# A change to a kernel

A Trainium2 kernel in raw Bass. Each change is traced through the code before it is run; then its result is given, and at the end why.

## The inputs

From the reference program:

~~~python
D_MODEL = 1024
BATCH = 1
SEQ = 256
DEPTH = 2
GRID_W = 64
CTX_LEN = 256
MLA_HEADS = 8
QK_NOPE = 64
QK_ROPE = 32
V_HEAD = 64
Q_LORA = 384
KV_LORA = 256
CONV_CH = 256
CONV_WIDTH = 31
SC_CH = 256
SC_WIDTH = 3
N_BRANCH = 3
D_FF = int(math.ceil(8 * D_MODEL / 3 / 256)) * 256
N_MOD = 6
ROPE_THETA = 10000.0
EPS = 1e-6
Q_BLOCK = 128
Q_A_END = Q_LORA
KV_A_END = Q_A_END + KV_LORA + QK_ROPE
GLU_END = KV_A_END + 2 * CONV_CH
SC_END = GLU_END + 3 * SC_CH
GATE_END = SC_END + N_BRANCH * D_MODEL
IN_COLS = GATE_END
kernel_name = 'hybrid_mla_conformer_shortconv_dit'
_drawn_inputs = setup_inputs
def setup_inputs(seed: int = 0) -> dict:
    key = jax.random.key(seed)
    ks = iter(jax.random.split(key, 32))
    def nrm(shape, scale):
        return jax.random.normal(next(ks), shape, jnp.float32) * scale
    def gain(shape):
        return 1.0 + nrm(shape, 0.02)
    return {
        'x': nrm((BATCH, SEQ, D_MODEL), 1.0),
        'c': nrm((BATCH, D_MODEL), 1.0),
        'ctx': nrm((BATCH, CTX_LEN, D_MODEL), 1.0),
        'c_ctx': nrm((D_MODEL,), 1.0),
        'w_mod': nrm((DEPTH, D_MODEL, N_MOD * D_MODEL), 0.5 * D_MODEL ** -0.5),
        'b_mod': nrm((DEPTH, N_MOD * D_MODEL), 0.01),
        'ln1_g': gain((DEPTH, D_MODEL)),
        'w_in': nrm((DEPTH, D_MODEL, IN_COLS), D_MODEL ** -0.5),
        'q_a_norm_g': gain((DEPTH, Q_LORA)),
        'w_q_b': nrm((DEPTH, Q_LORA, MLA_HEADS * (QK_NOPE + QK_ROPE)), Q_LORA ** -0.5),
        'kv_a_norm_g': gain((DEPTH, KV_LORA)),
        'w_kv_b': nrm((DEPTH, KV_LORA, MLA_HEADS * (QK_NOPE + V_HEAD)), KV_LORA ** -0.5),
        'w_mla_o': nrm((DEPTH, MLA_HEADS * V_HEAD, D_MODEL), (MLA_HEADS * V_HEAD) ** -0.5),
        'conv_dw': nrm((DEPTH, CONV_WIDTH, CONV_CH), CONV_WIDTH ** -0.5),
        'conv_dw_b': nrm((DEPTH, CONV_CH), 0.01),
        'conv_ln_g': gain((DEPTH, CONV_CH)),
        'conv_ln_b': nrm((DEPTH, CONV_CH), 0.01),
        'w_conv_o': nrm((DEPTH, CONV_CH, D_MODEL), CONV_CH ** -0.5),
        'sc_dw': nrm((DEPTH, SC_WIDTH, SC_CH), SC_WIDTH ** -0.5),
        'w_sc_o': nrm((DEPTH, SC_CH, D_MODEL), SC_CH ** -0.5),
        'w_o': nrm((DEPTH, D_MODEL, D_MODEL), D_MODEL ** -0.5),
        'ln2_g': gain((DEPTH, D_MODEL)),
        'w_ff1': nrm((DEPTH, D_MODEL, D_FF), D_MODEL ** -0.5),
        'w_ff3': nrm((DEPTH, D_MODEL, D_FF), D_MODEL ** -0.5),
        'w_ff2': nrm((DEPTH, D_FF, D_MODEL), D_FF ** -0.5),
        'final_g': gain((D_MODEL,)),
    }
def setup_inputs(seed=0):
    import zlib
    import numpy as np
    out = dict(_drawn_inputs(seed))
    spreads = {}
    factors = {'ctx': 4.631,
     'b_mod': 3.288,
     'ln1_g': 5.147,
     'q_a_norm_g': 27.337,
     'w_q_b': 2.718,
     'kv_a_norm_g': 26.359,
     'conv_dw_b': 64.0,
     'conv_ln_g': 200.0,
     'conv_ln_b': 200.0,
     'ln2_g': 21.222,
     'final_g': 23.082}
    for name, (base, spread) in spreads.items():
        noise = np.random.default_rng([zlib.crc32(name.encode()), seed]).standard_normal(out[name].shape)
        drawn = base * np.exp(spread * noise) if base else spread * noise
        out[name] = __import__('jax').numpy.asarray(drawn.astype(out[name].dtype))
    for name, factor in factors.items():
        out[name] = (out[name] * factor).astype(out[name].dtype)
    return out
~~~

## The kernel

This version passes the check below. Parts that the changes do not touch are left out, as marked.

~~~python
import math
from contextlib import ExitStack, contextmanager
import concourse.bass as bass
from concourse import mybir
D = 1024
SEQ = 256
DEPTH = 2
HEADS, NOPE, ROPE, VH = 8, 64, 32, 64
QL, KVL = 384, 256
CH = 256
TAPS, SC_TAPS = 31, 3
FF = 2816
GRID_W = 64
EPS = 1e-6
P = 128
DT = D // P
T = 2 * SEQ
KV0 = QL
ROPE0 = KV0 + KVL
GLU0 = ROPE0 + ROPE
SC0 = GLU0 + 2 * CH
GATE0 = SC0 + 3 * CH
# ... lines 23 to 28 stand in the diff
TURN = 16
STEPS = 8
STEP_AFTER = (5, 8, 11, 14)
BRANCH_FOLDS = [10, 11, 18, 19, 22, 23, 26, 27]
FF_VECTORS = [(0, 5, 2), (1, 0, 2), (1, 1, 2), (1, 2, 1), (1, 3, 1), (1, 4, 1), (1, 5, 1)]
FF_FOLDS = [4, 5, 6, 8, 9, 10, 12, 13, 14, *range(16, 63)]
FF_SUMS = [14, 24, 32, 40, 48, 56, 64]
WHOLE = DT - 2
WARMING = 8
BEFORE_STEPS, BEFORE_TILES = 16, 10
BEFORE_LAYER = 3
ROOT_AFTER = 12
LAST_BRANCH, LAST_FF = 39, 67
PARTS = 4
PART = DT // PARTS
LN1, LN2, QG, KVG, CB, LNG, LNB, CDW, SCW = 0, 8, 16, 19, 21, 23, 25, 27, 27 + 2 * TAPS
ROWS = SCW + 2 * SC_TAPS
N_VEC = 9 + 1
CVEC = 0
TAPS_BEFORE = 3
# ... lines 49 to 51 left out
PAIRS = HEADS // 2
# ... lines 53 to 68 left out
class Tally:
    def __init__(self):
        self.n, self.var, self.step = 0, None, 0
    def now(self):
        return self.n if self.var is None else self.var * self.step + self.n
# ... lines 74 to 77 left out
def turns(eng, times, steps):
    before = [(t, t.n, k) for t, k in steps]
    with eng.Fori(0, times) as i:
        for t, _, k in before:
            t.var, t.step = i, k
        yield i
    for t, n, k in before:
        assert t.n - n == k, (t.n - n, k, steps.index((t, k)))
        t.n, t.var, t.step = n + k * times, None, 0
class Tile:
    def __init__(self, bank, done, before, drained):
        self.bank, self.done, self.before, self.drained = bank, done, before, drained
class Place:
    def __init__(self):
        self.chunk, self.tiles, self.operand, self.unit, self.duo, self.square, self.added, self.heads, self.gates, self.mod = (Tally() for _ in range(10))
        self.turn = self.layers = self.fours = 0
        self.uses = [Tally() for _ in range(4)]
        self.ring = 0
# ... lines 96 to 102 left out
        before = self.uses[b].now()
        return Tile(b, self.tiles.next(), before, self.uses[b].next())
    @contextmanager
    def loop(self, eng, times, chunks=0, tiles=0, operands=0, units=0, duos=0, squares=0, heads=0, gates=0, mods=0, extra=()):
        self.ring = 0
        steps = [(self.chunk, chunks), (self.tiles, tiles), (self.operand, operands),
                 (self.unit, units), (self.duo, duos), (self.square, squares), (self.heads, heads), (self.gates, gates), (self.mod, mods), *extra]
        steps += [(u, (tiles - b + 3) // 4 if tiles > b else 0) for b, u in enumerate(self.uses)]
        assert times > 1 and chunks % SLOTS == 0
        with turns(eng, times, steps) as i:
            yield i
        self.ring = 0
def build(nc, x, c, ctx_in, c_ctx, w_mod, b_mod, ln1_g, w_in, q_a_norm_g, w_q_b, kv_a_norm_g,
          w_kv_b, w_mla_o, conv_dw, conv_dw_b, conv_ln_g, conv_ln_b, w_conv_o, sc_dw, w_sc_o,
          w_o, ln2_g, w_ff1, w_ff3, w_ff2, final_g, rope, out):
    F32, F32R = mybir.dt.float32, mybir.dt.float32r
    ACT, ALU, AX = mybir.ActivationFunctionType, mybir.AluOpType, mybir.AxisListType
    stack = ExitStack()
    with stack:
        def sb(name, shape, dt=F32):
            return stack.enter_context(nc.sbuf_tensor(name, shape, dt))
# ... lines 124 to 130 stand in the diff
        Hlo = sb("Hlo", [P, DT, T], F32R)
        G = sb("G", [P, DT, T])
        Uhi = sb("Uhi", [P, 9, T], F32R)
        Ulo = sb("Ulo", [P, 9, T], F32R)
        QT, CT0, AT0, CO0, SO0 = 0, 3, 5, 0, 2
        ATT = sb("ATT", [P, 7 * T])
        Qb = ATT[:, 0:2 * T].rearrange("p (h n) -> p h n", h=2)
        Kb = ATT[:, 2 * T:4 * T].rearrange("p (h n) -> p h n", h=2)
        PTs = ATT[:, 4 * T:6 * T].rearrange("p (h n) -> p h n", h=2)
        ROW = ATT[:, 6 * T:7 * T]
        PR = sb("PR", [P, 2, T])
        KR = PR[NOPE:NOPE + ROPE, 0, :]
        SWAP = [r ^ 8 for r in range(ROPE)]
        PAD = TAPS // 2
        U = sb("U", [P, 2, 2, SEQ + 2 * PAD])
        ACC = sb("ACC", [P, 2, T])
        C = sb("C", [P, 2, 2, SEQ + 2])
        BG = sb("BG", [P, 2, T])
        V = sb("V", [P, 4, HEADS * VH])
        SQ, TG = V[:, 0:2, :], V[:, 2:4, :]
        SUM = sb("SUM", [P, T])
        ROOT = sb("ROOT", [P, T])
        RT = sb("RT", [P, 4])
        LINES = sb("LINES", [P, 2, D])
        GATE_ROW, GAIN_ROW = LINES[:, 0, :], LINES[:, 1, :]
        RSTD = sb("RSTD", [P, T])
        Z = sb("Z", [P, 2, T])
        TAB = sb("TAB", [P, 2, T])
        COS, SIN = TAB[:, 0, :], TAB[:, 1, :]
        IDN = sb("IDN", [P, P])
        ONES = sb("ONES", [P, P])
        ROWSEL = sb("ROWSEL", [P, 64])
        PAR = sb("PAR", [P, 4, P])
        XS = PAR[:, 3, P // 2:P // 2 + 12].rearrange("p (a n) -> p a n", a=3)
        MOD = sb("MOD", [P, DEPTH, NMOD * DT, 2])
        AV = sb("AV", [P, DT, 2])
        CTH = sb("CTH", [P, 16])
        CS = sb("CS", [P, 2, DT])
        CV = sb("CV", [P, DT, 32])
        WARM = sb("WARM", [P, 8])
        NM = sb("NM", [P, 2])
        RS = sb("RS", [P, 2])
        RR = sb("RR", [P, 2])
# ... lines 174 to 192 left out
                         U[:, :, :, :].rearrange("p a b n -> p (a b n)"), C[:, :, :, :].rearrange("p a b n -> p (a b n)"))
                return space[k // 2][:, k % 2 * T:(k % 2 + 1) * T]
            return ATT[:, k * T:(k + 1) * T] if k < 6 else PR[:, k - 6, :]
        banks = [stack.enter_context(nc.psum_tensor(f"bank{b}", [P, T], F32)) for b in range(4)]
        S = [stack.enter_context(nc.psum_tensor(f"scores{b}", [P, T], F32)) for b in range(2)]
        PT = stack.enter_context(nc.psum_tensor("probsT", [P, T], F32))
        PV = stack.enter_context(nc.psum_tensor("attended", [P, T], F32))
        BY_TOKEN = [(S[0], S[1]), (PT, PV)]
        XT = G[:, 0:4, :]
        def channel_block(i, j):
            return 2 * (i % 2) + j
        def down_order():
            return [(0, (18, 19)), (1, (18, 19)), (2, (18, 19)), (0, (20, 21)), (1, (20, 21)), (2, (20, 21)), (3, (18, 19, 20, 21))]
        x_in = [sem("x_in"), sem("ctx_in")]
        x_squared = sem("x_squared")
        x_diag = sem("x_diag")
        x_spread = sem("x_spread")
        x_norm = sem("x_norm")
        shared_in = sem("shared_in")
# ... lines 212 to 221 stand in the diff
        first_in = [[sem(f"first_in{p}{e}") for e in range(DT // 2)] for p in range(PARTS)]
        first_used = sem("first_used")
        table_in = sem("table_in")
        mod_used = sem("mod_used")
        branch_in = [sem(f"branch_in{b}") for b in range(2)]
        branch_used = sem("branch_used")
        summed = sem("summed")
        selector = sem("selector")
        mod_rows = sem("mod_rows")
        mod_cols = sem("mod_cols")
        mod_done = sem("mod_done")
        tile_done = sem("tile_done")
        drained = [sem(f"drained{b}") for b in range(4)]
        sq_done = sem("sq_done")
        sq_summed = sem("sq_summed")
        root_done = sem("root_done")
        z_done = sem("z_done")
        op_hi = sem("op_hi")
        op_lo = sem("op_lo")
# ... lines 241 to 249 left out
        gate_tanh = sem("gate_tanh")
        out_ready = sem("out_ready")
        pool_step = sem("pool_step")
        conv_sq = sem("conv_sq")
        conv_v = sem("conv_v")
        conv_t = sem("conv_t")
        conv_s = sem("conv_s")
        q_ready = sem("q_ready")
        cond_tanh = sem("cond_tanh")
        cond_done = sem("cond_done")
        conv_a = sem("conv_a")
        fin_z = sem("fin_z")
        fin_root = sem("fin_root")
        rows_in = sem("rows_in")
        x_turned = sem("x_turned")
        x_kept = sem("x_kept")
        y_done = sem("y_done")
        fin_sq = sem("fin_sq")
        fin_sum = sem("fin_sum")
        fin_gain = sem("fin_gain")
# ... lines 270 to 302 stand in the diff
            if kind == "fours":
                at.fours += 1
# ... lines 305 to 311 stand in the diff
        def split_lo(eng, mine, at, kind):
# ... lines 313 to 319 stand in the diff
        def merged(k):
            return (Uhi[:, SO0 + k, :], Ulo[:, SO0 + k, :]) if k < DT - 1 else (Hhi[:, k, :], Hlo[:, k, :])
        NS = [2, 1]
        half = [slice(s * SEQ, (s + 1) * SEQ) for s in range(2)]
        def z_part(i):
            return Z[:, i // 2 % 2, half[i % 2]]
        def by_stream(ap, l):
            return ap.rearrange("p (s n) -> p s n", s=2)[:, 0:NS[l], :]
        def duos_of(l):
            return [(s * SEQ + q * P, 2 * s, 4 - 2 * s) for s in range(NS[l]) for q in range(2)]
        def stat_root(l, k):
            return k + 1 + (1 if l == 0 and k == 4 else 2 if l else 0) + 5 * l
# ... lines 332 to 347 stand in the diff
                if n >= MSLOTS:
                    sp.wait_ge(mod_used, n - MSLOTS + 1)
                sp.dma_start(mod_slot(m, stage),
                             w_mod[l][k * P:(k + 1) * P, v * D:(v + 1) * D]).then_inc(
                                 mod_in[m], 16)
                at.mod.next()
            def mod_branch(k):
                if k >= 2:
                    sp.wait_ge(branch_used, k - 1)
                sp.dma_start(branch_slot(k % 2), w_mod[0][k * P:(k + 1) * P, 4 * D:5 * D]).then_inc(
                    branch_in[k % 2], 16)
            def project(l, n):
                cols = [KV0, KV0 + CW, GLU0 + CH, ROPE0, 0, CW, 2 * CW, GLU0 + CH + CW]
                cols += [c0 + j * CW for c0 in (GLU0, SC0 + CH, SC0 + 2 * CH, SC0) for j in range(2)]
                load(w_in[l], 0, DT, cols[n], ROPE if cols[n] == ROPE0 else CW)
            sp.dma_start(G[:, 0:4, :].rearrange("p (t h) n -> p t (h n)", t=2),
                         x[0].rearrange("(t p) d -> p t d", p=P)).then_inc(x_in[0], 16)
            sp.dma_start(G[:, 4:8, :].rearrange("p (t h) n -> p t (h n)", t=2),
                         ctx_in[0].rearrange("(t p) d -> p t d", p=P)).then_inc(x_in[1], 16)
            for row, v in ((CVEC, c[0]), (CVEC + DT, c_ctx)):
                sp.dma_start(PST[row:row + DT, 0, 3 * P:4 * P],
# ... lines 369 to 371 left out
            for part in range(PARTS):
                if part == 2:
                    sp.wait_ge(x_squared, 4)
                    sp.wait_ge(tile_done, 2 * DT)
                if part == 3:
                    sp.wait_ge(first_used, 1)
                for k in range(DT):
                    sp.dma_start(first_slot(part, k).rearrange("p (s n) -> p s n", s=2),
                                 w_mod[0][k * P:(k + 1) * P, 0:2 * D].rearrange("p (s n) -> p s n", s=2)[
                                     :, :, part * PART * P:(part + 1) * PART * P]).then_inc(first_in[part][k // 2], 16)
                if part == 0:
                    project(0, AHEAD)
            sp.dma_start(TAB[:, :, :], rope).then_inc(table_in, 16)
            for l in range(DEPTH):
                wi = w_in[l]
                for n in range(16):
                    if l or n > AHEAD:
                        project(l, n)
                    if l == 0 and n >= 7:
                        if n == 7:
                            sp.wait_ge(first_used, PARTS)
                        ahead_of = {7: 4, 8: 6, 9: 8, 10: 10, 11: 12, 14: 14, 15: 16}
# ... lines 394 to 415 stand in the diff
                def gate(p, j):
                    load(wi, 0, DT, p * (2 * CW) + (GATE0 + j * CW), CW)
                keys(0)
                queries(0)
                values()
                for p in range(PAIRS - 1):
                    gate(p, 0)
                    keys(p + 1)
                    queries(p + 1)
                    gate(p, 1)
                for j in range(2):
                    gate(PAIRS - 1, j)
                for j in range(4):
                    load(w_mla_o[l], 0, 4, j * 2 * CW, 2 * CW)
                if l:
                    sp.dma_start(GAIN_ROW, final_g.partition_broadcast(P)).then_inc(rows_in, 16)
                if l == 0:
                    sp.wait_ge(pv_done, len(duos_of(0)) * PAIRS)
                sent = 0
                def loaded():
                    nonlocal sent
                    if l:
                        return
                    for k in range(STEPS):
                        if sent == (BRANCH_FOLDS[0] if k < 2 else min(BRANCH_FOLDS[k - 2] + 7, LAST_BRANCH)):
                            mod_branch(k)
                    sent += 1
                def branch(b, w, i, g):
                    for j in range(2):
                        load(wi, 0, DT, i * (4 * CW) + (GATE0 + b * D + (2 * g + j) * CW), CW)
                        loaded()
                    for j in range(2):
                        load(w[l], 0, 2, i * (4 * CW) + (2 * g + j) * CW, CW)
                        loaded()
                if l == 0:
                    for g in range(8):
                        branch(*((2, w_sc_o), (1, w_conv_o))[g // 4], g % 4 // 2, g % 2)
                else:
                    for b, w in ((2, w_sc_o), (1, w_conv_o)):
                        with at.loop(sp, 2, chunks=8) as i:
                            for g in range(2):
                                branch(b, w, i, g)
                for j in range(DT):
                    load(w_o[l], 0, DT, j * CW, CW)
                    loaded()
                if l:
                    for i in range(FF_PAIRS + 1):
                        if i < FF_PAIRS:
                            for w in (w_ff1, w_ff3):
                                for j in range(2):
                                    load(w[l], 0, DT, (2 * i + j) * P, CW)
                        if i:
                            for j in range(2):
                                load(w_ff2[l], (2 * i - 2 + j) * P, 1, 0, D)
                    break
                g0, sent = 0, 0
                def loaded():
                    nonlocal sent
                    if sent == 3:
                        sp.wait_ge(branch_used, STEPS)
                        sp.wait_ge(summed, 1)
                    for n in range(len(FF_FOLDS)):
                        if sent == (3 if n < MSLOTS else min(FF_FOLDS[n - MSLOTS] + 7, LAST_FF)):
                            of, v, _ = FF_VECTORS[n // STEPS]
                            mod(of, v, n % STEPS, "channels")
# ... lines 481 to 496 left out
            for b, h, src, ready, n in ((0, 0, 0, out_scaled, 1), (0, 1, 1, out_scaled, 2),
                                        (1, 0, 4, out_ready, 1), (1, 1, 3, out_scaled, 3)):
                sp.wait_ge(ready, n)
                sp.dma_start(out[0, b * P:(b + 1) * P, h * T:(h + 1) * T], X[:, src, :]).then_inc(stored, 16)
            sp.wait_ge(stored, 64)
        @block.gpsimd
        def _(pool):
            at = Place()
            step = Tally()
            def mark(ins):
                ins.then_inc(pool_step, 1)
                return step.next()
# ... lines 509 to 515 left out
            pool.wait_ge(pool_step, step.now())
# ... lines 517 to 540 left out
            def look(kind="plain"):
                split_lo(pool, 0, at, kind)
            for _ in range(AHEAD):
# ... lines 544 to 548 left out
            for l in range(DEPTH):
# ... lines 550 to 556 left out
                for _ in range(5 if l else 4):
                    step_in()
                at.square.n += 2
                for _ in range(2):
# ... lines 561 to 563 left out
                for _ in range(9):
                    step_in()
                for kind in ["plain", "keys", queries_kind(1)]:
                    look(kind)
                with at.loop(pool, PAIRS - 2, chunks=4):
                    for kind in pair_looks(0):
                        look(kind)
                for p in range(PAIRS - 2, PAIRS):
                    for kind in pair_looks(p):
                        look(kind)
                for kind in ahead(["plain"] * 4, branch_kinds(l)):
                    look(kind)
                with at.loop(pool, 3, chunks=8):
                    for kind in ahead(branch_kinds(l), branch_kinds(l)):
                        look(kind)
                for kind in ahead(branch_kinds(l), ["plain"] * AHEAD):
                    look(kind)
# ... lines 581 to 589 left out
                for g, n in enumerate(FF_GROUPS if l == 0 else []):
                    last = g == len(FF_GROUPS) - 1
                    with at.loop(pool, n // 2, chunks=4):
                        for _ in range(4):
# ... lines 594 to 600 left out
                    else:
                        with at.loop(pool, 2, chunks=4):
                            for _ in range(4):
                                look()
        @block.scalar
        def _(act):
            at = Place()
            def look(kind="plain"):
                split_hi(act, at, kind)
# ... lines 610 to 614 left out
            def square(src, n, i, count):
# ... lines 616 to 620 left out
                act.activation(SQ[:, slot, 0:n], src, ACT.Square).then_inc(sq_done, 1)
                at.square.next()
            def root(n, width):
                t = at.tile()
                act.wait_ge(tile_done, t.done)
                act.activation(ROOT[:, 0:n], banks[t.bank][:, 0:n], ACT.Sqrt, bias=EPS,
                               scale=1.0 / width).then_inc(root_done, 1)
# ... lines 628 to 631 left out
            def mod_row(part=None):
                n = P if part is not None else T if at.turn == PARTS else T // 2
                if at.turn == PARTS:
                    act.wait_ge(mod_used, TURN)
                elif part is None:
# ... lines 637 to 643 left out
            def operand(dst, src, z=True, scale=1.0):
# ... lines 645 to 647 left out
                act.activation(dst, src, ACT.Copy, scale=scale).then_inc(op_hi, 1)
# ... lines 649 to 671 left out
            for _ in range(2 * DT):
# ... lines 673 to 691 left out
            for l in range(DEPTH):
# ... lines 693 to 748 left out
                def keys_out(t):
                    act.wait_ge(tile_done, t.done)
                    for h in range(2):
                        last = act.activation(Kb[0:NOPE, h, :], banks[t.bank][h * NOPE:(h + 1) * NOPE, :], ACT.Copy)
                    last.then_inc(drained[t.bank], 1)
                def queries_out(t):
                    act.wait_ge(tile_done, t.done)
                    act.activation(Qb[0:NOPE, 0, 0:TQ], banks[t.bank][0:NOPE, 0:TQ], ACT.Copy,
                                   scale=SCALE).then_inc(q_nope, 1)
                    act.activation(Qb[0:NOPE, 1, 0:TQ], banks[t.bank][NOPE:2 * NOPE, 0:TQ], ACT.Copy,
# ... lines 759 to 772 left out
                def pair(p):
# ... lines 774 to 799 left out
                    if not last:
                        following = [at.tile() for _ in range(3 if queries_kind(p + 1) == "fours" else 2)]
# ... lines 802 to 820 left out
                for m in range(4):
                    for _ in range(2):
# ... lines 823 to 923 left out
                if l:
                    at.ring = 0
                    ahead_still = iter(range(6 * FF_PAIRS - AHEAD))
                    def unit():
                        if next(ahead_still, None) is not None:
# ... lines 929 to 1008 left out
        def _(dve):
            at = Place()
            step = Tally()
            add, mult, sub = ALU.add, ALU.mult, ALU.subtract
            def mark(ins):
                ins.then_inc(dve_step, 1)
                return step.next()
            def after_all():
                dve.wait_ge(dve_step, step.now())
# ... lines 1018 to 1021 left out
            def look(kind="plain"):
                split_lo(dve, 1, at, kind)
# ... lines 1024 to 1039 left out
            def fold(raw, k, streams, acc, done):
                for s in range(streams):
                    c = CV[:, k, s:s + 1]
                    if k == 0:
                        last = dve.tensor_scalar(acc(s), raw, c, None, mult)
                    else:
                        last = dve.scalar_tensor_tensor(acc(s), raw, c, acc(s), mult, add)
# ... lines 1047 to 1052 left out
            def fold_channels(c):
# ... lines 1054 to 1057 left out
                elif v > 1:
# ... lines 1059 to 1087 left out
            def low(dst, src, hi, scale=None, shift=None):
                dve.wait_ge(op_hi, at.operand.now() + 1)
                if scale is not None:
                    ins = [dve.scalar_tensor_tensor(dst, src, scale, hi.bitcast(F32), mult, sub)]
                elif shift is not None:
                    ins = [dve.scalar_tensor_tensor(dst[:, h], src[:, h], b, hi[:, h].bitcast(F32), add, sub)
                           for h, b in shift]
                else:
                    ins = [dve.tensor_tensor(dst, src, hi.bitcast(F32), sub)]
# ... lines 1097 to 1197 left out
            for l in range(DEPTH):
# ... lines 1199 to 1221 left out
                a, b = Z[0:ROPE, 0, :], Z[0:ROPE, 1, :]
                mark(dve.tensor_copy(a, banks[t.bank][ROPE:2 * ROPE, :]))
                after_all()
                dve.tensor_tensor(b, banks[t.bank][0:ROPE, :], a, add).then_inc(drained[t.bank], 1)
# ... lines 1226 to 1228 left out
                mark(dve.tensor_tensor(b, b, COS[0:ROPE, :], mult))
                mark(dve.tensor_tensor(a, a, SIN[0:ROPE, :], mult))
# ... lines 1231 to 1255 left out
                def tap(w, start):
                    for j in range(2):
                        dve.wait_ge(dve_step, step.now() - 1)
# ... lines 1259 to 1276 left out
                for w in range(SC_TAPS):
                    for j in range(2):
                        wt = PAR[:, l, SCW + 2 * w + j:SCW + 2 * w + j + 1]
                        src, acc = C[:, j, 0:NS[l], w:w + SEQ], by_stream(Z[:, j, :], l)
                        if w == 0:
                            mark(dve.tensor_scalar(acc, src, wt, None, mult))
                        else:
                            dve.wait_ge(dve_step, step.now() - 1)
                            mark(dve.scalar_tensor_tensor(acc, src, wt, acc, mult, add))
                for j in range(2):
# ... lines 1287 to 1289 left out
                    dve.wait_ge(dve_step, step.now() - 1 + j)
# ... lines 1291 to 1306 left out
                def rope_queries(p):
# ... lines 1308 to 1311 left out
                    for h in range(2):
                        i = ROPE * (2 * (p % 2) + h)
                        at.heads.next()
                        dve.tensor_tensor(Qb[NOPE:NOPE + ROPE, h, 0:TQ], Z[i:i + ROPE, 0, 0:TQ], Z[i:i + ROPE, 1, 0:TQ],
# ... lines 1316 to 1321 left out
                for _ in range(4):
# ... lines 1323 to 1326 left out
                def do_taps(n):
                    for _ in range(n):
# ... lines 1329 to 1384 left out
                def look_and_fold(kind="plain"):
                    nonlocal looked
                    look(kind)
# ... lines 1388 to 1413 left out
                def centred():
                    for _ in range(2 if l else 0):
# ... lines 1416 to 1447 left out
                def merged_low(i):
                    for k in (2 * i, 2 * i + 1):
                        hi, lo = merged(k)
                        low(lo[:, 0:TQ], G[:, k, 0:TQ], hi[:, 0:TQ], scale=0.5)
# ... lines 1452 to 1502 left out
                if l:
                    at.ring = 0
                    ahead_still = iter(range(6 * FF_PAIRS - AHEAD))
                    def unit():
                        if next(ahead_still, None) is not None:
# ... lines 1508 to 1596 left out
        def _(pe):
# ... lines 1598 to 1603 left out
            def chunk():
                slot, n = at.chunk.n % SLOTS, at.chunk.n
                if at.chunk.var is None:
                    pe.wait_ge(lo_done[slot], n // SLOTS + 1)
                else:
                    pe.wait_ge(lo_done[slot], at.chunk.var * (at.chunk.step // SLOTS) + (n // SLOTS + 1))
                at.chunk.next()
                return slot
            def split_product(dst, k, terms, ready=None):
                for j in range(k):
                    if ready is not None:
# ... lines 1615 to 1624 left out
            def gemm(slot, width, col, m, k, ops, o0, n, ready=None):
                t = new_tile()
                def terms(j):
                    a = j * width + col
                    hi, lo = ops(o0 + j)
                    return Whi[:, slot, a:a + m], Wlo[:, slot, a:a + m], hi[:, 0:n], lo[:, 0:n]
# ... lines 1631 to 1633 left out
            def tile_of(m, k, ops, o0, n, ready=None, width=None):
                _, last = gemm(chunk(), width or m, 0, m, k, ops, o0, n, ready)
                last.then_inc(tile_done, 1)
            def tiles_together(slots, ns, ready, before={}, inside={}, ops=normed):
                tiles = [new_tile() for _ in slots]
                for j in range(DT + 1):
                    if j in before:
                        before[j]()
                    if j < DT:
                        pe.wait_ge(op_hi, ready + j + 1)
                        for t, slot, n in zip(tiles, slots, ns):
                            w, dst = slice(j * P, (j + 1) * P), banks[t.bank][:, 0:n]
                            pe.matmul(dst, Whi[:, slot, w], ops(j)[0][:, 0:n], start=j == 0, stop=False)
                            pe.matmul(dst, Wlo[:, slot, w], ops(j)[0][:, 0:n], start=False, stop=False)
                    if j in inside:
                        inside[j]()
                    if j:
                        pe.wait_ge(op_lo, ready + j)
                        for t, slot, n in zip(tiles, slots, ns):
                            w, dst = slice((j - 1) * P, j * P), banks[t.bank][:, 0:n]
                            last = pe.matmul(dst, Whi[:, slot, w], ops(j - 1)[1][:, 0:n], start=False, stop=j == DT)
                            if j == DT:
                                last.then_inc(tile_done, 1)
            def half_product(t, slot, k, ops, s, a, b, ready):
                for j in range(a, b):
                    pe.wait_ge(op_lo, ready + j + 1)
                    w, dst = slice(j * P, (j + 1) * P), banks[t.bank][:, half[s]]
                    hi, lo = ops(j)
                    pe.matmul(dst, Whi[:, slot, w], hi[:, half[s]], start=j == 0, stop=False)
                    pe.matmul(dst, Whi[:, slot, w], lo[:, half[s]], start=False, stop=False)
                    last = pe.matmul(dst, Wlo[:, slot, w], hi[:, half[s]], start=False, stop=j == k - 1)
                return last
            def seam_tiles(k, ops, ready):
                slots = [chunk() for _ in range(2)]
# ... lines 1668 to 1685 left out
            def staggered_tiles(ready, context_total, third_whole):
                slots = [chunk() for _ in range(2)]
                tiles = [new_tile() for _ in range(2)]
                def together(s, slots, tiles, between=None):
                    r = ready + s * DT
                    for j in range(DT + 1):
                        if j < DT:
                            pe.wait_ge(op_hi, r + j + 1)
                            for t, slot in zip(tiles, slots):
                                w, dst = slice(j * P, (j + 1) * P), banks[t.bank][:, half[s]]
                                pe.matmul(dst, Whi[:, slot, w], Hhi[:, j, half[s]], start=j == 0, stop=False)
                                pe.matmul(dst, Wlo[:, slot, w], Hhi[:, j, half[s]], start=False, stop=False)
                        if j:
                            pe.wait_ge(op_lo, r + j)
                            for t, slot in zip(tiles, slots):
                                w, dst = slice((j - 1) * P, j * P), banks[t.bank][:, half[s]]
                                last = pe.matmul(dst, Whi[:, slot, w], Hlo[:, j - 1, half[s]], start=False, stop=j == DT)
# ... lines 1703 to 1707 left out
                slots.append(chunk())
# ... lines 1709 to 1716 left out
            def rotation(slot, t, j, ready):
                both = Whi[:, slot, 0:DT * 2 * ROPE].rearrange("p (g n) -> p g n", g=DT)
                dst = banks[t.bank]
                pe.wait_ge(op_lo, ready + j + 1)
                if j == 0:
                    pe.matmul(dst[0:2 * ROPE, :], both[:, j, :], Hhi[:, j, :], start=True, stop=False)
                last = pe.matmul(dst[0:ROPE, :], both[:, j, 0:ROPE], Hlo[:, j, :], start=False, stop=False)
                if j:
                    last = pe.matmul(dst[0:2 * ROPE, :], both[:, j, :], Hhi[:, j, :], start=False, stop=j == DT - 1)
                return last
            def opening(ready):
                slots = [chunk() for _ in range(AHEAD)]
                tiles = [new_tile() for _ in range(AHEAD)]
                def high(j, some=range(AHEAD)):
                    pe.wait_ge(op_hi, ready + j + 1)
                    for q in some:
                        w, dst = slice(j * P, (j + 1) * P), banks[tiles[q].bank][:, :]
                        pe.matmul(dst, Whi[:, slots[q], w], Hhi[:, j, :], start=j == 0, stop=False)
                        pe.matmul(dst, Wlo[:, slots[q], w], Hhi[:, j, :], start=False, stop=False)
                def low(j, some=range(AHEAD)):
                    pe.wait_ge(op_lo, ready + j + 1)
                    for q in some:
                        last = pe.matmul(banks[tiles[q].bank][:, :], Whi[:, slots[q], j * P:(j + 1) * P], Hlo[:, j, :],
# ... lines 1740 to 1747 left out
                slot, t = chunk(), new_tile()
# ... lines 1749 to 1773 left out
            def first_tiles(ns, ready, before={}, inside={}, ops=normed):
                slots = [chunk() for _ in ns]
# ... lines 1776 to 1788 left out
            def mod_step():
                k = at.mod.n // 2
                raw = []
                for _ in range(2):
                    m, n = at.mod.n % MSLOTS, at.mod.n
                    pe.wait_ge(mod_in[m], 16 * (n // MSLOTS + 1))
                    raw.append(mod_slot(m, "projection"))
                    at.mod.next()
                for j in range(4):
                    last = pe.matmul(S[0][32 * j:32 * (j + 1), :], CV[:, k, :],
                                     raw[j // 2][:, (j % 2) * T:(j % 2 + 1) * T], start=k == 0, stop=k == STEPS - 1)
# ... lines 1800 to 1815 left out
            def first_steps(part):
                if part:
                    pe.wait_ge(mod_rows, part)
                for k in range(STEPS):
                    if k % 2 == 0:
                        pe.wait_ge(first_in[part][k // 2], 32)
                    raw = first_slot(part, k)
                    for j in range(4):
                        last = pe.matmul(S[0][32 * j:32 * (j + 1), 0:P], CV[:, k, :], raw[:, j * P:(j + 1) * P],
# ... lines 1825 to 1840 left out
            def down_product(q, slot, u, f):
                b, h = divmod(q, 2)
                tokens, dst, w = slice(b * P, (b + 1) * P), BY_TOKEN[b][h][:, :], slice(h * T, (h + 1) * T)
                pe.matmul(dst, Uhi[:, u, tokens], Whi[:, slot, w], start=f == 0, stop=False)
                pe.matmul(dst, Ulo[:, u, tokens], Whi[:, slot, w], start=False, stop=False)
                return pe.matmul(dst, Uhi[:, u, tokens], Wlo[:, slot, w], start=False, stop=f == 2 * FF_PAIRS - 1)
# ... lines 1847 to 1856 left out
            def keep_busy(n):
                for _ in range(n):
                    pe.matmul(S[1][:, 0:P], ONES[:, :], ONES[:, :], start=True, stop=True)
            keep_busy(WARMING)
            for i in range(2 * DT):
# ... lines 1862 to 1865 left out
                for j in range(2):
                    src = G[:, 4 * g + 2 * j + k // 4, (k % 4) * P:(k % 4 + 1) * P]
                    last = pe.transpose(banks[t.bank][:, j * P:(j + 1) * P], src, IDN[:, :])
# ... lines 1869 to 1888 left out
            for l in range(DEPTH):
# ... lines 1890 to 1909 left out
                if l:
                    slot, t = chunk(), new_tile()
# ... lines 1912 to 1916 left out
                for _ in range(2):
# ... lines 1918 to 1921 left out
                for _ in range(8):
                    projection(TQ)
                at.operand.n += DT + 5
                def keys_tile():
                    t, last = gemm(chunk(), P, 0, P, 2, O, CT0, T)
                    last.then_inc(tile_done, 1)
                    return t
                def query_tile(slot, what):
                    wq = [w[:, slot, what * 3 * P:(what + 1) * 3 * P].rearrange("p (k n) -> p k n", k=3)
                          for w in (Whi, Wlo)]
# ... lines 1932 to 1939 left out
                slot = chunk()
                nopes = query_tile(slot, 0)
                query_tile(slot, 1)
                slot, vt = chunk(), []
                for tt in range(4):
                    t, cols = new_tile(), slice(tt * P, (tt + 1) * P)
                    split_product(banks[t.bank][:, :], 2,
                                  lambda k: (Uhi[:, CT0 + k, cols], Ulo[:, CT0 + k, cols],
                                             Whi[:, slot, k * T:(k + 1) * T],
                                             Wlo[:, slot, k * T:(k + 1) * T])).then_inc(tile_done, 1)
# ... lines 1950 to 1955 left out
                def gate_parts(*ends):
                    slot, t, j = chunk(), new_tile(), 0
                    for end in ends:
                        for j in range(j, end):
                            w, dst = slice(j * P, (j + 1) * P), banks[t.bank][:, 0:TQ]
                            pe.matmul(dst, Whi[:, slot, w], Hhi[:, j, 0:TQ], start=j == 0, stop=False)
                            pe.matmul(dst, Whi[:, slot, w], Hlo[:, j, 0:TQ], start=False, stop=False)
                            last = pe.matmul(dst, Wlo[:, slot, w], Hhi[:, j, 0:TQ], start=False, stop=j == DT - 1)
# ... lines 1964 to 1967 left out
                def scores(d, h):
# ... lines 1969 to 1978 left out
                    pe.matmul(S[h][:, 0:kt * P], Qb[0:NOPE + ROPE, h, col:col + P],
                              Kb[0:NOPE + ROPE, h, k0 * P:(k0 + kt) * P], start=True, stop=True).then_inc(qk_done, 1)
# ... lines 1981 to 1998 left out
                for p in range(PAIRS):
# ... lines 2000 to 2010 left out
                    for d in range(len(duos) - 1):
# ... lines 2012 to 2017 left out
                        elif not more:
                            next(gate_b)
                        else:
# ... lines 2021 to 2023 left out
                            if d == (1 if fours else 2) or l == 1:
                                slot = chunk()
# ... lines 2026 to 2035 left out
                    for _ in gate_b:
# ... lines 2037 to 2039 left out
                def mla(ready=None):
                    slot = chunk()
                    tiles = [new_tile() for _ in range(2)]
                    for j in range(4):
                        if ready and j == 3:
                            pe.wait_ge(op_lo, ready)
                        for q, t in enumerate(tiles):
                            dst, w = banks[t.bank][:, 0:TQ], slice(j * 2 * CW + q * P, j * 2 * CW + (q + 1) * P)
                            pe.matmul(dst, Whi[:, slot, w], Uhi[:, AT0 + j, 0:TQ], start=j == 0, stop=False)
                            pe.matmul(dst, Whi[:, slot, w], Ulo[:, AT0 + j, 0:TQ], start=False, stop=False)
                            last = pe.matmul(dst, Wlo[:, slot, w], Uhi[:, AT0 + j, 0:TQ], start=False, stop=j == 3)
                            if j == 3:
                                last.then_inc(tile_done, 1)
                def over_channels(src):
                    t = new_tile()
                    for j in range(2):
                        last = pe.matmul(banks[t.bank][:, 0:TQ], ONES[:, :], src[:, j, 0:TQ], start=j == 0, stop=j == 1)
                    last.then_inc(tile_done, 1)
                mla(at.operand.n)
                for _ in range(3):
# ... lines 2060 to 2100 left out
                if l:
# ... lines 2102 to 2104 left out
                    for i in range(FF_PAIRS + 1):
# ... lines 2106 to 2110 left out
                        if 1 <= i < FF_PAIRS - 1:
                            for j in range(2):
                                slot, f = chunk(), 2 * (i - 1) + j
# ... lines 2114 to 2118 left out
                    for q, blocks in down_order():
                        for f in blocks:
                            if f not in slots:
                                slots[f] = chunk()
# ... lines 2123 to 2127 left out
                for g, n in enumerate(FF_GROUPS):
# ... lines 2129 to 2149 left out
                    for _ in range(n // 2 - (1 if g == 0 else 0)):
# ... lines 2151 to 2161 left out
_INS = ["x", "c", "ctx", "c_ctx", "w_mod", "b_mod", "ln1_g", "w_in", "q_a_norm_g", "w_q_b", "kv_a_norm_g",
        "w_kv_b", "w_mla_o", "conv_dw", "conv_dw_b", "conv_ln_g", "conv_ln_b", "w_conv_o", "sc_dw", "w_sc_o",
        "w_o", "ln2_g", "w_ff1", "w_ff3", "w_ff2", "final_g"]
def kernel(**inputs):
# ... lines 2166 to 2170 left out
    for name in _INS:
        a = np.ascontiguousarray(inputs[name])
        arrays[f"in_{name}"] = a
        args.append(nc.dram_tensor(f"in_{name}", a.shape, mybir.dt.from_np(a.dtype), kind="ExternalInput").ap())
    token = np.arange(SEQ)
    inv = np.power(np.float32(10000.0), -np.arange(0, ROPE // 2, 2, dtype=np.float32) / np.float32(ROPE // 2))
    cos, sin = np.ones((ROPE, T), np.float32), np.zeros((ROPE, T), np.float32)
    for r in range(ROPE):
        pos = (token // GRID_W if r < ROPE // 2 else token % GRID_W).astype(np.float32)
# ... lines 2180 to 2182 left out
    arrays["rope"] = np.stack([np.tile(cos, (P // ROPE, 1)), np.tile(sin, (P // ROPE, 1))], axis=1)
    args.append(nc.dram_tensor("rope", (P, 2, T), mybir.dt.float32, kind="ExternalInput").ap())
    args.append(nc.dram_tensor("out", (1, SEQ, D), mybir.dt.float32, kind="ExternalOutput").ap())
# ... lines 2186 to 2188 left out
~~~

## The check

Each version is built for the chip and then run in the instruction-level simulator with its race detector on. The run must end, and the outputs must be finite and agree with the reference within bounds. A version can fail by a data race, a semaphore race, a deadlock, NaN or inf, wrong values, a read of memory that it has not written, or a refusal by the build. The simulator fills memory that was never written with NaN and refuses most reads of bytes that still belong to an earlier tile. The race detector takes semaphore waits and drains, with what follows from them, as order. Queue order serves between TensorE's matmuls and transposes, except in the row-tile case below; on another engine it does not order a compute instruction's write after an earlier compute instruction's read, whatever the distance. It also counts as data races, when nothing orders them, two engines on one PSUM bank and 32-partition quadrant, reads included; two matmuls from different row tiles of one tiling mode into one bank and quadrant; and two Pool instructions in which different Q7 cores both read or both write the same 16 partitions, the cores being counted from each operand's start partition. A wait on an engine's compute instruction covers its earlier compute instructions. Most reads of SBUF or PSUM bytes last written under another tensor's name are refused, padding included.

## Change 1, to the kernel above

~~~diff
--- before.py
+++ after.py
@@ -23,6 +23,7 @@
 SCALE = (NOPE + ROPE) ** -0.5
 CW = P
 SLOTS = 4
+RAWS = 5
 SLOT = DT * CW
 NMOD = 6
 MSLOTS = 4
@@ -124,7 +125,7 @@
         def sem(name):
             return stack.enter_context(nc.semaphore(name))
         X = sb("X", [P, DT, T])
-        Wraw = sb("Wraw", [P, SLOTS, SLOT])
+        Wraw = sb("Wraw", [P, RAWS, SLOT])
         Whi = sb("Whi", [P, SLOTS, SLOT], F32R)
         Wlo = sb("Wlo", [P, SLOTS, SLOT], F32R)
         Hhi = sb("Hhi", [P, DT, T], F32R)
@@ -212,10 +213,9 @@
         vec_in = sem("vec_in")
         consts = sem("consts")
         padded = sem("padded")
-        raw_in = [sem(f"raw_in{b}") for b in range(SLOTS)]
+        raw_in = [sem(f"raw_in{b}") for b in range(RAWS)]
         values_in = sem("values_in")
         fours_in = sem("fours_in")
-        slot_free = sem("slot_free")
         hi_done = sem("hi_done")
         lo_done = [sem(f"lo_done{b}") for b in range(SLOTS)]
         mod_in = [sem(f"mod_in{b}") for b in range(MSLOTS)]
@@ -270,33 +270,31 @@
         out_scaled = sem("out_scaled")
         stored = sem("stored")
         block = stack.enter_context(nc.Block())
-        def parts(kind, slot):
+        def parts(kind, slot, raws):
             if kind in ("plain", "short", "values"):
                 n = SLOT // 4 if kind == "short" else SLOT
-                return [(Wraw[:, slot, 0:n], Whi[:, slot, 0:n], Wlo[:, slot, 0:n])]
+                return [(Wraw[:, raws, 0:n], Whi[:, slot, 0:n], Wlo[:, slot, 0:n])]
             if kind == "keys":
-                raw = Wraw[:, slot, 0:4 * P].rearrange("p (k h e d) -> p k h e d", k=2, h=2, e=2)
+                raw = Wraw[:, raws, 0:4 * P].rearrange("p (k h e d) -> p k h e d", k=2, h=2, e=2)
                 hi, lo = (w[:, slot, 0:2 * P].rearrange("p (k h d) -> p k h d", k=2, h=2) for w in (Whi, Wlo))
                 return [(raw[:, :, :, 0, :], hi, lo)]
             if kind == "rope":
                 both = Whi[:, slot, 0:DT * 2 * ROPE].rearrange("p (g e n) -> p g e n", g=DT, e=2)
-                src = Wraw[:, slot, 0:DT * ROPE].rearrange("p (g n) -> p g n", g=DT)
+                src = Wraw[:, raws, 0:DT * ROPE].rearrange("p (g n) -> p g n", g=DT)
                 return [(src, both[:, :, 0, :], both[:, :, 1, :])]
-            own = Wraw[:, slot, 0:6 * (NOPE + ROPE)].rearrange("p (k h n) -> p k h n", k=3, h=2)
+            own = Wraw[:, raws, 0:6 * (NOPE + ROPE)].rearrange("p (k h n) -> p k h n", k=3, h=2)
             res = [(own[:, :, :, 0:NOPE],
                     *(w[:, slot, 0:3 * P].rearrange("p (k h n) -> p k h n", k=3, h=2) for w in (Whi, Wlo)))]
             if kind == "fours":
                 hi, lo = (w[:, slot, 3 * P:6 * P].rearrange("p (k h n) -> p k h n", k=3, h=4) for w in (Whi, Wlo))
-                other = Wraw[:, slot, 6 * (NOPE + ROPE):6 * (NOPE + 2 * ROPE)].rearrange("p (k h n) -> p k h n", k=3, h=2)
+                other = Wraw[:, raws, 6 * (NOPE + ROPE):6 * (NOPE + 2 * ROPE)].rearrange("p (k h n) -> p k h n", k=3, h=2)
                 res.append((own[:, :, :, NOPE:NOPE + ROPE], hi[:, :, 0:2, :], lo[:, :, 0:2, :]))
                 res.append((other, hi[:, :, 2:4, :], lo[:, :, 2:4, :]))
             return res
         def split_hi(act, at, kind):
-            slot, n = at.chunk.n % SLOTS, at.chunk.n
-            if at.chunk.var is None:
-                act.wait_ge(raw_in[slot], 16 * (n // SLOTS + 1))
-            else:
-                act.wait_ge(raw_in[slot], at.chunk.var * (16 * at.chunk.step // SLOTS) + 16 * (n // SLOTS + 1))
+            n = at.chunk.n
+            slot, raws = n % SLOTS, n % RAWS
+            act.wait_ge(raw_in[raws], 16 * (n // RAWS + 1))
             if kind == "values":
                 at.layers += 1
                 act.wait_ge(values_in, 16 * at.layers)
@@ -305,7 +303,7 @@
                 act.wait_ge(fours_in, 48 * at.fours)
             if at.tiles.n:
                 act.wait_ge(tile_done, at.tiles.now())
-            for raw, hi, _ in parts(kind, slot):
+            for raw, hi, _ in parts(kind, slot, raws):
                 last = act.activation(hi, raw, ACT.Copy)
             last.then_inc(hi_done, 1)
             at.chunk.next()
@@ -313,7 +311,7 @@
             slot = at.chunk.n % SLOTS
             if slot % 2 == mine if at.split_by_slot else mine:
                 eng.wait_ge(hi_done, at.chunk.now() + 1)
-                for raw, hi, lo in parts(kind, slot):
+                for raw, hi, lo in parts(kind, slot, at.chunk.n % RAWS):
                     last = eng.tensor_tensor(lo, raw, hi.bitcast(F32), ALU.subtract)
                 last.then_inc(lo_done[slot], 1)
             at.chunk.next()
@@ -332,16 +330,16 @@
         @block.sync
         def _(sp):
             at = Place()
+            def raw_free():
+                n = at.chunk.n
+                if n >= RAWS:
+                    sp.wait_ge(lo_done[(n - RAWS) % SLOTS], (n - RAWS) // SLOTS + 1)
+                return n % RAWS
             def load(w, row0, k, col, width):
-                slot, n = at.chunk.n % SLOTS, at.chunk.n
-                if at.chunk.var is not None:
-                    sp.wait_ge(lo_done[slot], at.chunk.var * (at.chunk.step // SLOTS) + n // SLOTS)
-                    sp.sem_inc(slot_free, 1)
-                elif n >= SLOTS:
-                    sp.wait_ge(lo_done[slot], n // SLOTS)
-                sp.dma_start(Wraw[:, slot, 0:k * width].rearrange("p (k n) -> p k n", k=k),
+                raws = raw_free()
+                sp.dma_start(Wraw[:, raws, 0:k * width].rearrange("p (k n) -> p k n", k=k),
                              w[row0:row0 + k * P, bass.ds(col, width)].rearrange(
-                                 "(k p) n -> p k n", p=P)).then_inc(raw_in[slot], 16)
+                                 "(k p) n -> p k n", p=P)).then_inc(raw_in[raws], 16)
                 at.chunk.next()
             def mod(l, v, k, stage):
                 m, n = at.mod.n % MSLOTS, at.mod.n
@@ -394,22 +392,21 @@
                         while at.mod.n < ahead_of.get(n, 0):
                             mod(0, 2 + at.mod.n % 2, at.mod.n // 2, "projection")
                 def values():
-                    slot, n = at.chunk.n % SLOTS, at.chunk.n
-                    sp.wait_ge(lo_done[slot], n // SLOTS)
+                    raws = raw_free()
                     for k in range(2):
-                        sp.dma_start(Wraw[:, slot, k * T:(k + 1) * T].rearrange("p (h d) -> p h d", h=HEADS),
+                        sp.dma_start(Wraw[:, raws, k * T:(k + 1) * T].rearrange("p (h d) -> p h d", h=HEADS),
                                      w_kv_b[l][k * P:(k + 1) * P, :].rearrange(
                                          "p (h e d) -> p h e d", e=2, d=VH)[:, :, 1, :]).then_inc(
-                                             (raw_in[slot], values_in)[k], 16)
+                                             (raw_in[raws], values_in)[k], 16)
                     at.chunk.next()
                 def keys(p):
                     load(w_kv_b[l], 0, 2, p * (2 * P), 2 * P)
                 def queries(p):
-                    slot, n = at.chunk.n % SLOTS, 2 * (NOPE + ROPE)
+                    raws, n = at.chunk.n % RAWS, 2 * (NOPE + ROPE)
                     load(w_q_b[l], 0, 3, p * n, n)
                     if queries_kind(p) == "fours":
                         for k in range(3):
-                            sp.dma_start(Wraw[:, slot, 3 * n + 2 * k * ROPE:3 * n + 2 * (k + 1) * ROPE].rearrange(
+                            sp.dma_start(Wraw[:, raws, 3 * n + 2 * k * ROPE:3 * n + 2 * (k + 1) * ROPE].rearrange(
                                              "p (h d) -> p h d", h=2),
                                          w_q_b[l][k * P:(k + 1) * P, (p + 1) * n:(p + 2) * n].rearrange(
                                              "p (h d) -> p h d", h=2)[:, :, NOPE:NOPE + ROPE]).then_inc(fours_in, 16)
~~~

### Trace

1. Hunks in order.
- `RAWS = 5` is new.
- `Wraw` grows from 4 to 5 buffers of 4096 bytes per partition.
- `raw_in` becomes 5 semaphores and `slot_free` goes.
- `parts` takes a `raws` index for `Wraw`; `Whi` and `Wlo` keep `slot`.
- `split_hi` waits on `raw_in[n % RAWS]` with a constant and loses its loop form.
- `split_lo` reads `Wraw[:, at.chunk.n % RAWS]`.
- `raw_free` replaces SP's waits in `load`, including the loop form with `at.chunk.var`.
- `values` and `queries` write `Wraw[:, raws]`.

2. Space is close enough to add up. In KiB: `X` 16, `Wraw` 20, `Whi` and `Wlo` 32, `Hhi` and `Hlo` 32, `G` 16, `Uhi` and `Ulo` 36, `ATT` 14, `PR` 4, `ACC` 4, `BG` 4, `V` 8, `SUM`, `ROOT` and `RSTD` 6, `LINES` 8, `Z` 4, `TAB` 4, `IDN` and `ONES` 1, `PAR` 2, `CV` 1. That is 212 KiB = 217088 bytes. `U` adds 4576, `C` 4128, `ROWSEL` 256, `MOD` 768 and the small tensors about 264, giving 227080. The active partition is 229376 bytes, so 2296 remain. The Trainium skill's SBUF page also names a 16 KiB descriptor scratch. The earlier version already takes 222984 bytes, more than 208 KiB, so that carveout evidently is not the binding limit here. Lines 174 to 192 may allocate more, and are left out. No refusal follows from the printed lines.

3. Straight-line reuse of a raw buffer. For n = 5, SP waits on `lo_done[(5 - 5) % 4]`, that is `lo_done[0] >= 1`, which is the low split of chunk 0. For n = 18 (`values`), it waits on `lo_done[13 % 4 = 1] >= 13 // 4 + 1 = 4`. Chunks 1, 5, 9 and 13 make the fourth increment. Act's read in `split_hi` precedes that, through `hi_done`. Reuse outside loops is ordered.

4. Straight-line arrival. Chunk 5 is the second DMA on `raw_in[0]`, and Act waits for 16 * (5 // 5 + 1) = 32. The second DMA is issued only after chunk 0's split, which itself followed the first 16. Only one DMA at a time is in flight on each `raw_in` semaphore. `values` posts one 16 to `raw_in` and one to `values_in`, as before, and `fours_in` keeps its total. These counts agree.

5. Does the looser raw wait expose `Whi`? Formerly the arrival of chunk n implied the low split of n-4; now it implies only that of n-5. Before Act overwrites `Whi[:, slot]` it runs `act.wait_ge(tile_done, at.tiles.now())`. That wait already has to cover TensorE's reads of chunk n-4, and TensorE's `chunk()` waits on `lo_done[slot]` before them. The old split is therefore covered where that tile count covers the matmuls. Act's counting lines are largely left out, but the need is unchanged.

6. `queries` computes `raws` before `load` advances the counter, and `load` uses the same n. Both the main DMA and the extra ones address the same buffer. For chunk 17 that is buffer 2, guarded by `raw_free` inside `load`, issued earlier on SP. This closes.

7. Loops. `turns` yields once inside `eng.Fori`, so the body is traced once; `t.var = i` carries the trip and `t.n` stays a Python number. `now()` adds `var * step`, but `at.chunk.n % RAWS` is fixed. The old index `n % SLOTS` was safe because `loop` asserts `chunks % SLOTS == 0`. Is the chunk step a multiple of 5? The printed loops use `chunks=4` and `chunks=8`, so a buffer index traced in trip 0 is wrong in trip 1.

8. Which loops meet this in layer 0? SP sends 16 projections (0 to 15), then `keys(0)` 16, `queries(0)` 17, `values` 18, `gate(0, 0)` 19, `keys(1)` 20, `queries(1)` 21, then the gate chunk 22. SP is unrolled here. Pool looks at `["plain", "keys", queries_kind(1)]`, which matches 19 to 21, then enters `at.loop(pool, PAIRS - 2, chunks=4)`: two trips, 22 to 25 and 26 to 29.

9. First trip on Pool: chunk 22 has slot 2 and buffer 2, and SP's buffer is 22 % 5 = 2. Correct. Second trip, same instruction, chunk 26: `hi_done` waits for the right total through `now()`, and slot 2 is right, but the read is still `Wraw[:, 2]`. SP put chunk 26 in buffer 1.

10. What orders that read? Buffer 2 held chunk 22, and SP sends chunk 27 there (27 % 5 = 2) after `lo_done[2] >= 22 // 4 + 1 = 6`, which is the trip-0 split of chunk 22. Nothing ties that DMA to Pool's trip-1 read for chunk 26: SP may start 27 before, during or after it, and Pool waits only for the high part of 26. This is a read against a DMA write of the same bytes, unordered. The value would also be wrong, since low = another chunk - high of 26.

11. Does Pool act on slot 2? `slot % 2 == mine if at.split_by_slot else mine` gives Pool even slots when the split is on. Where `split_by_slot` is set is left out, so this instance depends on it. `at.loop(pool, 3, chunks=8)` has the same fault.

12. An instance free of that flag is in layer 1: SP runs `with at.loop(sp, 2, chunks=8)` around `branch`. In trip 1 the `raw_free` waits carry trip-0 constants, already met, because the `at.chunk.var` term was removed. SP issues all eight DMAs again at once, into the trip-0 buffers, without waiting for readers. Within eight loads on five buffers, three buffers are written twice back to back. These are unordered DMA writes and reads; the Trainium skill's DMA page says DMAs are not ordered by their queue. The shared `raw_in` semaphores become racy there too, but later than layer 0's loops.

13. Deadlock first? SP waits on past splits and Pool on `hi_done` totals; neither lacks an increment in layer 0's pair loop, since counts remain whole. So the run reaches the conflicting access.

14. Weighing: the fixed `% RAWS` index in runtime loops is met first at Pool's second trip in layer 0, and SP's lost loop waits make a race in layer 1 regardless of the flag. Wrong values and a semaphore race are secondary. The forecast is a data race on `Wraw`.

Verdict before the run: it fails with a data race (chance of passing: 4 in 100).

### Result

The version failed with a data race.

~~~text
RaceCondition: Single-core race (core 0)
WRITE(Wraw) without proper synchronization with prior op WRITE(Wraw) that updates raw_in2 to 608, but this WRITE only waited on raw_in2 >= 592. Both are SDMA packets (numbered per (queue, engine) ring, over the whole run, in the order their producers registered them): prior is packets on HWDGE queue of SP (qSPDynamicHW) engines 0,1,2,3,4,5,6,7,8,9,10,11,12,13,14,15 (#319 on engine 0); current is packets on HWDGE queue of SP (qSPDynamicHW) engines 0,1,2,3,4,5,6,7,8,9,10,11,12,13,14,15 (#322 on engine 0): same ring (engine 0), but no packet from #319 up to (not including) #322 carries DMB or WB, [cut]
Prior Instruction I-666 :  SP DMACopy out=[dt.float32@Wraw_set+2048:[[5120, 128], [128, 8], [1, 128]], R64[SP_bcreg0_lo:SP_bcreg0_hi]] in=[dt.float32@in_w_in_set:R[SP_tmp_664][[5024, 128], [643072, 8], [1, 128]], R64[SP_bcreg0_lo:SP_bcreg0_hi]] queue=qSPDynamicHW mode=Copy oob_is_err=True cce_op=AluOpType.bypass single_packet=False ant_dge_precooked=True  update:S[raw_in2]+=16
Current Instruction I-636 :  SP DMACopy out=[dt.float32@Wraw_set+2048:[[5120, 128], [128, 8], [1, 128]], R64[SP_bcreg0_lo:SP_bcreg0_hi]] in=[dt.float32@in_w_in_set:R[SP_tmp_634][[5024, 128], [643072, 8], [1, 128]], R64[SP_bcreg0_lo:SP_bcreg0_hi]] queue=qSPDynamicHW mode=Copy oob_is_err=True cce_op=AluOpType.bypass single_packet=False ant_dge_precooked=True  update:S[raw_in2]+=16
~~~

## Why change 1 failed

Another version passed the same check. Against the failing version:

~~~diff
--- before.py
+++ after.py
@@ -444,14 +444,8 @@
                     for j in range(2):
                         load(w[l], 0, 2, i * (4 * CW) + (2 * g + j) * CW, CW)
                         loaded()
-                if l == 0:
-                    for g in range(8):
-                        branch(*((2, w_sc_o), (1, w_conv_o))[g // 4], g % 4 // 2, g % 2)
-                else:
-                    for b, w in ((2, w_sc_o), (1, w_conv_o)):
-                        with at.loop(sp, 2, chunks=8) as i:
-                            for g in range(2):
-                                branch(b, w, i, g)
+                for g in range(8):
+                    branch(*((2, w_sc_o), (1, w_conv_o))[g // 4], g % 4 // 2, g % 2)
                 for j in range(DT):
                     load(w_o[l], 0, DT, j * CW, CW)
                     loaded()
~~~

The layer 1 branch loads run inside `at.loop(sp, 2, chunks=8)`. Its body is traced once, while `raw_free` uses only the Python number `at.chunk.n`: it returns `n % RAWS` and waits on a constant `lo_done` value. The removed loop branch had added `at.chunk.var * (at.chunk.step // SLOTS)` to that wait.

The eight loads of a body put positions 0 and 5 in one buffer. Both are `load(wi, 0, DT, ...)`, matching the [128, 8], [1, 128] shape of I-636 and I-666. The counts 592 and 608 are the 37th and 38th arrivals on `raw_in2`, which is chunks 182 and 187 by n // 5 + 1.

Trip 0 runs I-666 for chunk 187. In trip 1, I-636 waits again on trip 0's count for chunk 177, already met, and writes buffer 2. SP's waits prove 592 (chunk 182 was split before 187 was sent), not 608. Chunk 190 also belongs in buffer 0, since 8 is no multiple of 5.

The repair's plain `for g in range(8)` unrolls SP, so index and wait follow the real chunk number. That is a cure. A chip would be harmed: one queue does not order a DMA's write after an earlier DMA's write, and chunk 187 may be overwritten unread.

The trace in hindsight. Step 12 holds the real cause: trip-0 constants already met and loads reissued into trip-0 buffers. The trace ranked another fault above it.

Step 14, "is met first at Pool's second trip in layer 0", is false: the reported pair is two SP writes in the layer 1 loop. Step 11's "`at.loop(pool, 3, chunks=8)` has the same fault" is false too: the passing version keeps that Pool loop and the pair loop unchanged. With `split_by_slot` off, `else mine` is 0 for Pool, so it reads no raw buffer; that this holds there is likely, since the flag's lines are left out. Steps 9 and 10 rested on that unseen flag, as step 11 admitted.

The pass settles step 2's space doubt, since `Wraw` keeps five buffers.

To carry over. When a ring's depth stops dividing the chunk step of a runtime loop, check every loop that really touches the ring: its once-traced buffer index and its constant wait must both follow the trip. First confirm that the engine's loop body issues an access at all, as with `mine` equal to 0.
